# A change to a kernel

A Trainium2 kernel in raw Bass. Each change is traced through the code before it is run; then its result is given, and at the end why.

## The inputs

From the reference program:

~~~python
D_MODEL = 2048
BATCH = 1
SEQ = 256
DEPTH = 1
MEM_LEN = 256
MIX_WIDTH = D_MODEL
POOL_WIDTH = D_MODEL // 4
POOL_WINDOWS = (2, 4, 8, 16)
POOL_GROUP = POOL_WIDTH // len(POOL_WINDOWS)
SWA_HEAD_DIM = 64
SWA_WIDTH = D_MODEL // 2
SWA_HEADS = SWA_WIDTH // SWA_HEAD_DIM
SWA_KV_HEADS = 4
SWA_KV_WIDTH = SWA_KV_HEADS * SWA_HEAD_DIM
WINDOW = 128
BLOCK = 128
ROPE_THETA = 500000.0
ROPE_DIM = SWA_HEAD_DIM // 4
MEM_HEADS = 4
MEM_WIDTH = D_MODEL // 4
MEM_HEAD_DIM = MEM_WIDTH // MEM_HEADS
IN_WIDTH = POOL_WIDTH + SWA_WIDTH + 2 * SWA_KV_WIDTH + MEM_WIDTH
PEER_HEADS = 8
N_KEYS = 128
N_EXPERTS = N_KEYS * N_KEYS
PEER_TOPK = 16
QUERY_DIM = 256
HALF_DIM = QUERY_DIM // 2
PEER_CHUNK = 128
ALPHA = (2.0 * DEPTH) ** 0.25
BETA = (8.0 * DEPTH) ** -0.25
LN_EPS = 1e-5
NEG = -1e30
kernel_name = "hymba_pool_swa_mem_peer_deepnorm"
_drawn_inputs = setup_inputs
def setup_inputs(seed: int = 0) -> dict:
    key = jax.random.key(seed)
    ks = jax.random.split(key, 20)
    f32 = jnp.float32
    L, D = DEPTH, D_MODEL
    nrm = lambda k, shape, scale: jax.random.normal(k, shape, f32) * scale
    return {
        "x": nrm(ks[0], (BATCH, SEQ, D), 1.0),
        "mem": nrm(ks[1], (BATCH, MEM_LEN, D), 1.0),
        "positions": jnp.broadcast_to(jnp.arange(SEQ, dtype=jnp.int32)[None, :], (BATCH, SEQ)),
        "w_in": nrm(ks[2], (L, D, IN_WIDTH), D ** -0.5),
        "w_mem_kv": nrm(ks[3], (L, D, 2 * MEM_WIDTH), D ** -0.5),
        "w_pool": nrm(ks[4], (L, len(POOL_WINDOWS), POOL_GROUP, POOL_GROUP), POOL_GROUP ** -0.5),
        "pool_scale": 1.0 + nrm(ks[5], (L, POOL_WIDTH), 0.02),
        "attn_sinks": nrm(ks[6], (L, SWA_HEADS), 0.5),
        "w_out": nrm(ks[7], (L, MIX_WIDTH, D), BETA * MIX_WIDTH ** -0.5),
        "ln1_g": 1.0 + nrm(ks[8], (L, D), 0.02),
        "ln1_b": nrm(ks[9], (L, D), 0.02),
        "w_peer_q": nrm(ks[10], (L, D, PEER_HEADS * QUERY_DIM), D ** -0.5),
        "sub_keys_1": nrm(ks[11], (L, N_KEYS, HALF_DIM), HALF_DIM ** -0.5),
        "sub_keys_2": nrm(ks[12], (L, N_KEYS, HALF_DIM), HALF_DIM ** -0.5),
        "expert_u": nrm(ks[13], (L, N_EXPERTS, D), D ** -0.5),
        "expert_v": nrm(ks[14], (L, N_EXPERTS, D), BETA),
        "ln2_g": 1.0 + nrm(ks[15], (L, D), 0.02),
        "ln2_b": nrm(ks[16], (L, D), 0.02),
    }
def setup_inputs(seed=0):
    import zlib
    import numpy as np
    out = dict(_drawn_inputs(seed))
    spreads = {}
    factors = {'pool_scale': 3.211, 'attn_sinks': 7.125, 'ln2_g': 2.748, 'ln2_b': 2.902}
    for name, (base, spread) in spreads.items():
        noise = np.random.default_rng([zlib.crc32(name.encode()), seed]).standard_normal(out[name].shape)
        drawn = base * np.exp(spread * noise) if base else spread * noise
        out[name] = __import__('jax').numpy.asarray(drawn.astype(out[name].dtype))
    for name, factor in factors.items():
        out[name] = (out[name] * factor).astype(out[name].dtype)
    return out
~~~

## The kernel

This version passes the check below. Parts that the changes do not touch are left out, as marked.

~~~python
import concourse.bass as bass
from concourse import mybir
from contextlib import ExitStack
F32 = mybir.dt.float32
F32R = mybir.dt.float32r
I32 = mybir.dt.int32
U32 = mybir.dt.uint32
ALU = mybir.AluOpType
ACT = mybir.ActivationFunctionType
AX = mybir.AxisListType
P = 128
D = 2048
S = 256
T = S // P
KC = D // P
POOL_W, SWA_W, KV_W, MEM_W = 512, 1024, 256, 512
WINDOWS = (2, 4, 8, 16)
PAD = WINDOWS[-1]
HEADS, HD = 16, 64
MHEADS, MHD = 4, 128
ROPE = HD // 4
HALF = ROPE // 2
THETA = 500000.0
PHEADS, KEYS, TOPK = 8, 128, 16
PICKS = PHEADS * TOPK
ALPHA = 2.0 ** 0.25
EPS = 1e-5
NEG = -1e30
LOWEST = -3.0e38
PI = 3.14159265358979
ROUND = 12582912.0
TWO_PI = (6.28125, 0.0019350051879882812, 3.0199159819e-07)
COLS = 1024
PAIR = 2
UNITS = KC // PAIR
RAW = 2
SPLIT = 2
RING = 8
PRESET = RING + TOPK
GROUPS = (
# ... lines 41 to 50 left out
def hybrid_layer(nc, x, mem, positions, w_in, w_mem_kv, w_pool, pool_scale, attn_sinks, w_out, ln1_g, ln1_b,
                 w_peer_q, sub_keys_1, sub_keys_2, expert_u, expert_v, ln2_g, ln2_b, out):
    ctx = ExitStack()
    with ctx:
        def sb(name, shape, dt, where=ctx):
            return where.enter_context(nc.sbuf_tensor(name, shape, dt))
        def sem(name):
            return ctx.enter_context(nc.semaphore(name))
        resid = sb("resid", [P, T, D], F32)
        scores_sb = sb("scores_sb", [P, HEADS, S], F32)
        ident = sb("ident", [P, P], F32)
# ... lines 62 to 65 left out
        iota16 = sb("iota16", [P, TOPK], F32)
        ps = ctx.enter_context(nc.psum_tensor("ps", [P, 8, 512], F32))
        mix = ExitStack()
        probs = sb("probs", [P, HEADS, S], F32, mix)
        xT_hi = sb("xT_hi", [P, KC, S], F32R, mix)
        xT_lo = sb("xT_lo", [P, KC, S], F32R, mix)
        yT_hi = sb("yT_hi", [P, KC, S], F32R, mix)
        yT_lo = sb("yT_lo", [P, KC, S], F32R, mix)
# ... lines 74 to 76 left out
        kv = sb("kv", [P, T, 2 * KV_W], F32, mix)
# ... lines 78 to 92 left out
        turns = sb("turns", [P, 2, T, HALF], F32, mix)
# ... lines 94 to 111 left out
        peer = ExitStack()
        rows = [sb(f"rows{i}", [P, D], F32, peer) for i in range(RING)]
        acc = sb("acc", [P, T, D], F32, peer)
        gain2 = sb("gain2", [P, 2, D], F32, peer)
        s12 = sb("s12", [P, 2 * PHEADS, KEYS], F32, peer)
        left = sb("left", [P, 2048], F32, peer)
        cand = sb("cand", [P, PHEADS, TOPK, TOPK], F32, peer)
        hit = sb("hit", [P, PHEADS, TOPK, TOPK], F32, peer)
        top_v = sb("top_v", [P, 2 * PHEADS, TOPK], F32, peer)
        top_i = sb("top_i", [P, 2 * PHEADS, TOPK], U32, peer)
        top_if = sb("top_if", [P, 2 * PHEADS, TOPK], F32, peer)
        best_v = sb("best_v", [P, PHEADS, TOPK], F32, peer)
        best_p = sb("best_p", [P, PHEADS, TOPK], U32, peer)
        digits = sb("digits", [P, 2, PHEADS, TOPK], U32, peer)
        digits_f = sb("digits_f", [P, 2, PHEADS, TOPK], F32, peer)
        chosen = sb("chosen", [P, 2, PHEADS, TOPK], F32, peer)
        experts = sb("experts", [P, T, PICKS], I32, peer)
        window = sb("window", [P, 2, TOPK], I32, peer)
        gate = sb("gate", [P, T, PHEADS, TOPK], F32, peer)
        gate_sum = sb("gate_sum", [P, PHEADS], F32, peer)
        hid = sb("hid", [P, T, PICKS], F32, peer)
        act_h = sb("act_h", [P, T, PICKS], F32, peer)
        weight = sb("weight", [P, T, PICKS], F32, peer)
        peer.close()
        x_in, mem_in, small_in, gain_in, gain2_in, out_done = (
            sem(n) for n in ("x_in", "mem_in", "small_in", "gain_in", "gain2_in", "out_done"))
# ... lines 138 to 145 left out
        dve_step = sem("dve_step")
# ... lines 147 to 152 left out
        keys_turned, keys_out = sem("keys_turned"), sem("keys_out")
        pooled, pool_done = sem("pooled"), sem("pool_done")
        var_ready, std_ready, normed = sem("var_ready"), sem("std_ready"), sem("normed")
        s12_done, s12_out = sem("s12_done"), sem("s12_out")
        routed, gate_in, gate_e = sem("routed"), sem("gate_in"), sem("gate_e")
        window_set = sem("window_set")
        row_in = [sem(f"row_in{i}") for i in range(RING)]
        rows_used = sem("rows_used")
        gelu_done, acc_set = sem("gelu_done"), sem("acc_set")
# ... lines 162 to 169 left out
        def _(sp):
            sp.dma_start(resid[:], x[0].rearrange("(t p) d -> p t d", p=P)).then_inc(x_in, 16)
            sp.dma_start(scores_sb[:].rearrange("p h s -> p (h s)").rearrange("p (t d) -> p t d", t=T),
                         mem[0].rearrange("(t p) d -> p t d", p=P)).then_inc(mem_in, 16)
# ... lines 174 to 191 left out
            for g in range(len(GROUPS)):
                for j in range(UNITS):
                    u = unit_of(g, j)
                    if u >= RAW:
                        sp.wait_ge(w_lo, u - RAW + 1)
                    for c0, src in source(g, j):
                        sp.dma_start(raw[:, u % RAW, :, c0:c0 + src.shape[2]], src).then_inc(w_in_sem[u % RAW], 16)
                if g == OUT0:
                    sp.wait_ge(pt_done, 16)
                    sp.dma_start(probs_flat[:, 0:D], ln1_g[0:1, :].to_broadcast([P, D])).then_inc(gain_in, 16)
                    sp.dma_start(probs_flat[:, D:2 * D], ln1_b[0:1, :].to_broadcast([P, D])).then_inc(gain_in, 16)
            sp.wait_ge(keys_out, 1)
            sp.dma_start(gain2[:, 0, :], ln2_g[0:1, :].to_broadcast([P, D])).then_inc(gain2_in, 16)
            sp.dma_start(gain2[:, 1, :], ln2_b[0:1, :].to_broadcast([P, D])).then_inc(gain2_in, 16)
            for t in range(T):
                sp.wait_ge(normed, T + t + 1)
                sp.dma_start(out[0, t * P:(t + 1) * P, :], acc[:, t, :]).then_inc(out_done, 16)
            sp.wait_ge(out_done, 16 * T)
        def pieces(g):
            return 2 if GROUPS[g][0] == "pool_qm" else 1
# ... lines 212 to 223 left out
        def _(pool):
            nc.gpsimd.memset(ident[:], 0.0).then_inc(consts, 1)
            nc.gpsimd.memset(mask[:], 0.0).then_inc(consts, 1)
            nc.gpsimd.memset(win_a[:], 0.0).then_inc(consts, 1)
            pool.wait_ge(consts, 3)
            nc.gpsimd.affine_select(out=ident[:], in_=ident[:], compare_op=ALU.not_equal, fill=1.0, base=0,
                                    pattern=[[-1, P]], channel_multiplier=1).then_inc(consts, 1)
            nc.gpsimd.affine_select(out=mask[:, 0, :], in_=mask[:, 0, :], compare_op=ALU.is_gt, fill=NEG, base=0,
                                    pattern=[[1, P]], channel_multiplier=-1).then_inc(consts, 1)
            nc.gpsimd.affine_select(out=mask[:, 1, :], in_=mask[:, 1, :], compare_op=ALU.is_ge, fill=NEG, base=0,
                                    pattern=[[-1, P]], channel_multiplier=1).then_inc(consts, 1)
            nc.gpsimd.iota(iota16[:], [[1, TOPK]], base=0, channel_multiplier=0,
                           allow_small_or_imprecise_dtypes=True).then_inc(consts, 1)
            nc.gpsimd.iota(inv_count[:], [[1, PAD]], base=1, channel_multiplier=0,
                           allow_small_or_imprecise_dtypes=True).then_inc(consts, 1)
            for phase in range(2 * T):
                t, table = phase // 2, (expert_u, expert_v)[phase % 2]
                first = phase * PICKS
                pool.wait_ge(routed, t + 1)
                with pool.Fori(0, PHEADS // 2) as i:
                    for half in range(2):
                        pool.wait_ge(rows_used, i * (2 * TOPK) + (first + half * TOPK + RING))
                        nc.gpsimd.tensor_copy(window[:, half, :],
                                              experts[:, t, bass.ds(i * (2 * TOPK) + half * TOPK, TOPK)]
                                              ).then_inc(window_set, 1)
                        pool.wait_ge(window_set, i * 2 + (phase * PHEADS + half + 1))
                        for k in range(TOPK):
                            pool.wait_ge(rows_used, i * (2 * TOPK) + (first + half * TOPK + k + 1 + TOPK))
                            pool.nop(nofuse=True)
                            nc.gpsimd.indirect_dma_start(
                                rows[k % RING][:], None, table[0],
                                bass.IndirectOffsetOnAxis(ap=window[:, half, k:k + 1], axis=0)
                            ).then_inc(row_in[k % RING], 16)
        @block.scalar
        def _(act):
            act.dma_start(pos_i[:], positions[0].rearrange("(t p) -> p t", p=P),
                          allow_slow_non_contiguous=True).then_inc(small_in, 16)
            act.dma_start(scale_sb[:], pool_scale[0].rearrange("(c p) -> p c", p=P),
                          allow_slow_non_contiguous=True).then_inc(small_in, 16)
            act.dma_start(sinks[:], attn_sinks[0:1, :].to_broadcast([P, HEADS])).then_inc(small_in, 16)
            act.dma_start(w_pool_sb[:], w_pool[0].rearrange("g c d -> c g d")).then_inc(small_in, 16)
            act.dma_start(keys_rows[:, 0, :], sub_keys_1[0]).then_inc(small_in, 16)
            act.dma_start(keys_rows[:, 1, :], sub_keys_2[0]).then_inc(small_in, 16)
            def turn_out(first, dst):
                for b in range(KC // 2):
                    act.wait_ge(turned, first + b + 1)
# ... lines 270 to 344 left out
            for t in range(T):
                act.wait_ge(var_ready, t + 1)
                nc.scalar.activation(rstd[:, t, 0:1], rstd[:, t, 1:2], ACT.Sqrt).then_inc(std_ready, 1)
            turn_out(16, xT_hi)
# ... lines 349 to 351 left out
            read_out(PEER1, (0, 2), lambda b: peer_qT[:, 4 + b, :])
            act.wait_ge(keys_turned, 1)
            nc.scalar.activation(keysT[:].rearrange("p a k -> p (a k)"), ps[:, 4, 0:2 * KEYS], ACT.Copy
                                 ).then_inc(keys_out, 1)
            def route(t):
                for b in range(4):
                    act.wait_ge(s12_done, 4 * t + b + 1)
                    if t and b == 0:
                        act.wait_ge(routed, t)
                    nc.scalar.activation(s12[:, 4 * b:4 * b + 4, :].rearrange("p a s -> p (a s)"),
                                         ps[:, 4 * (1 - t) + b, :], ACT.Copy).then_inc(s12_out, 1)
                act.wait_ge(gate_in, t + 1)
                nc.scalar.activation(gate[:, t], gate[:, t], ACT.Exp).then_inc(gate_e, 1)
            def gelu(t):
                act.wait_ge(rows_used, PRESET + (2 * t + 1) * PICKS)
                nc.scalar.activation(act_h[:, t, :], hid[:, t, :], ACT.Gelu).then_inc(gelu_done, 1)
            route(0)
            for t in range(T):
                nc.scalar.activation(acc[:, t, :], resid[:, t, :], ACT.Copy, scale=ALPHA).then_inc(acc_set, 1)
            gelu(0)
            route(1)
            for t in range(T):
                if t:
                    gelu(t)
                act.wait_ge(var_ready, T + t + 1)
                nc.scalar.activation(rstd[:, t, 0:1], rstd[:, t, 1:2], ACT.Sqrt).then_inc(std_ready, 1)
        @block.vector
        def _(dve):
            steps = [0]
            def link(ins):
                steps[0] += 1
                ins.then_inc(dve_step, 1)
                dve.wait_ge(dve_step, steps[0])
            def turn_low(first, hi, lo):
                for b in range(KC // 2):
                    dve.wait_ge(turned_hi, first + b + 1)
# ... lines 388 to 532 left out
            def norm(tile, t, n, gain, shift):
                for c in range(4):
                    last = nc.vector.bn_stats(stats[:, t, c, :], tile[:, 512 * c:512 * (c + 1)])
                link(last)
                link(nc.vector.bn_aggr(moments[:, t, :], stats[:, t].rearrange("p c k -> p (c k)")))
                nc.vector.tensor_scalar(rstd[:, t, 1:2], moments[:, t, 1:2], EPS, None, ALU.add
                                        ).then_inc(var_ready, 1)
                dve.wait_ge(std_ready, n + 1)
                link(nc.vector.reciprocal(rstd[:, t, 2:3], rstd[:, t, 0:1]))
                link(nc.vector.tensor_tensor(rstd[:, t, 3:4], rstd[:, t, 2:3], rstd[:, t, 2:3], ALU.mult))
                link(nc.vector.tensor_tensor(rstd[:, t, 3:4], rstd[:, t, 3:4], rstd[:, t, 1:2], ALU.mult))
                link(nc.vector.tensor_scalar(rstd[:, t, 3:4], rstd[:, t, 3:4], -0.5, 1.5, ALU.mult, ALU.add))
                link(nc.vector.tensor_tensor(rstd[:, t, 2:3], rstd[:, t, 2:3], rstd[:, t, 3:4], ALU.mult))
                link(nc.vector.tensor_scalar(tile, tile, moments[:, t, 0:1], rstd[:, t, 2:3],
                                             ALU.subtract, ALU.mult))
                link(nc.vector.tensor_tensor(tile, tile, gain, ALU.mult))
                nc.vector.tensor_tensor(tile, tile, shift, ALU.add).then_inc(normed, 1)
# ... lines 550 to 559 left out
            def top16(n, values, rest, best, index):
                for r in range(n):
                    last = nc.vector.max(best(r)[:, 0:8], values(r))
                link(last)
                for r in range(n):
                    last = nc.vector.match_replace(rest(r), best(r)[:, 0:8], values(r), LOWEST)
                link(last)
                for r in range(n):
                    last = nc.vector.max(best(r)[:, 8:16], rest(r))
                link(last)
                for r in range(n):
                    nc.vector.max_index(index(r)[:, 0:8], best(r)[:, 0:8], values(r))
                    last = nc.vector.max_index(index(r)[:, 8:16], best(r)[:, 8:16], rest(r))
                link(last)
            def route(t):
                dve.wait_ge(s12_out, 4 * (t + 1))
                left3 = left[:].rearrange("p (r k) -> p r k", k=KEYS)
                top16(2 * PHEADS, lambda r: s12[:, r, :], lambda r: left3[:, r, :],
                      lambda r: top_v[:, r, :], lambda r: top_i[:, r, :])
                nc.vector.tensor_copy(top_if[:], top_i[:])
                tv = top_v[:].rearrange("p (h a) k -> p h a k", a=2)
                link(nc.vector.tensor_tensor(
                    cand[:], tv[:, :, 0, :].unsqueeze(3).to_broadcast([P, PHEADS, TOPK, TOPK]),
                    tv[:, :, 1, :].unsqueeze(2).to_broadcast([P, PHEADS, TOPK, TOPK]), ALU.add))
                left4 = left[:].rearrange("p (h k) -> p h k", k=TOPK * TOPK)
                top16(PHEADS, lambda h: cand[:, h].rearrange("p a b -> p (a b)"), lambda h: left4[:, h, :],
                      lambda h: best_v[:, h, :], lambda h: best_p[:, h, :])
                nc.vector.tensor_tensor(gate[:, t], best_v[:], best_v[:, :, 0:1].to_broadcast([P, PHEADS, TOPK]),
                                        ALU.subtract).then_inc(gate_in, 1)
                nc.vector.tensor_scalar(digits[:, 0], best_p[:], 4, None, ALU.logical_shift_right)
                link(nc.vector.tensor_scalar(digits[:, 1], best_p[:], TOPK - 1, None, ALU.bitwise_and))
                link(nc.vector.tensor_copy(digits_f[:], digits[:]))
                tif = top_if[:].rearrange("p (h a) k -> p h a k", a=2)
                for a in range(2):
                    link(nc.vector.tensor_tensor(
                        hit[:], digits_f[:, a].unsqueeze(3).to_broadcast([P, PHEADS, TOPK, TOPK]),
                        iota16[:].unsqueeze(1).unsqueeze(1).to_broadcast([P, PHEADS, TOPK, TOPK]), ALU.is_equal))
                    link(nc.vector.tensor_tensor(
                        hit[:], hit[:], tif[:, :, a, :].unsqueeze(2).to_broadcast([P, PHEADS, TOPK, TOPK]), ALU.mult))
                    link(nc.vector.reduce_sum(chosen[:, a], hit[:], AX.X))
                nc.vector.scalar_tensor_tensor(out=experts[:, t, :], in0=chosen[:, 0].rearrange("p h k -> p (h k)"),
                                               scalar=float(KEYS), in1=chosen[:, 1].rearrange("p h k -> p (h k)"),
                                               op0=ALU.mult, op1=ALU.add).then_inc(routed, 1)
                dve.wait_ge(gate_e, t + 1)
                link(nc.vector.reduce_sum(gate_sum[:], gate[:, t], AX.X))
                link(nc.vector.reciprocal(gate_sum[:], gate_sum[:]))
                link(nc.vector.tensor_tensor(gate[:, t], gate[:, t],
                                             gate_sum[:].unsqueeze(2).to_broadcast([P, PHEADS, TOPK]), ALU.mult))
            def gathered(i, first, k):
                dve.wait_ge(row_in[k % RING], i * (16 * TOPK // RING) + 16 * ((first + k) // RING + 1))
            route(0)
            for t in range(T):
                first = 2 * t * PICKS
                with dve.Fori(0, PHEADS) as i:
                    for k in range(TOPK):
                        gathered(i, first, k)
                        nc.vector.scalar_tensor_tensor(
                            out=rows[k % RING][:], in0=rows[k % RING][:], scalar=1.0, in1=resid[:, t, :],
                            op0=ALU.mult, op1=ALU.mult,
                            accum_out=hid[:, t, bass.ds(i * TOPK + k, 1)]).then_inc(rows_used, 1)
                if t == 0:
                    route(1)
                dve.wait_ge(gelu_done, t + 1)
                link(nc.vector.tensor_tensor(weight[:, t, :], act_h[:, t, :], gate[:, t].rearrange("p h k -> p (h k)"),
                                             ALU.mult))
                first += PICKS
                dve.wait_ge(acc_set, T)
                with dve.Fori(0, PHEADS) as i:
                    for k in range(TOPK):
                        gathered(i, first, k)
                        dve.wait_ge(rows_used, i * TOPK + (first + k + PRESET))
                        nc.vector.scalar_tensor_tensor(
                            out=acc[:, t, :], in0=rows[k % RING][:], scalar=weight[:, t, bass.ds(i * TOPK + k, 1)],
                            in1=acc[:, t, :], op0=ALU.mult, op1=ALU.add).then_inc(rows_used, 1)
                dve.wait_ge(rows_used, PRESET + first + PICKS)
                dve.wait_ge(gain2_in, 32)
                norm(acc[:, t, :], t, T + t, gain2[:, 0, :], gain2[:, 1, :])
        @block.tensor
        def _(pe):
            def turn(first, src):
                for b in range(KC // 2):
                    if first + b >= 4:
                        pe.wait_ge(turned_lo, first + b - 3)
                    for c in range(2):
                        for t in range(T):
# ... lines 645 to 791 left out
            pe.wait_ge(evac, n_evac[PEER1 + 1])
            pe.wait_ge(keys_out, 1)
            scT = scores_sb[:]
            for t in range(T):
# ... lines 796 to 802 left out
_INS = ["x", "mem", "positions", "w_in", "w_mem_kv", "w_pool", "pool_scale", "attn_sinks", "w_out", "ln1_g", "ln1_b",
        "w_peer_q", "sub_keys_1", "sub_keys_2", "expert_u", "expert_v", "ln2_g", "ln2_b"]
def kernel(**inputs):
# ... lines 806 to 810 left out
    for name in _INS:
        a = np.ascontiguousarray(inputs[name])
        arrays[name] = a
        args.append(nc.dram_tensor(name, a.shape, mybir.dt.from_np(a.dtype), kind="ExternalInput").ap())
    args.append(nc.dram_tensor("out", (1, S, D), F32, kind="ExternalOutput").ap())
# ... lines 816 to 819 left out
~~~

## The check

Each version is built for the chip and then run in the instruction-level simulator with its race detector on. The run must end, and the outputs must be finite and agree with the reference within bounds. A version can fail by a data race, a semaphore race, a deadlock, NaN or inf, wrong values, a read of memory that it has not written, or a refusal by the build. The simulator fills memory that was never written with NaN and refuses most reads of bytes that still belong to an earlier tile. The race detector takes semaphore waits and drains, with what follows from them, as order. Queue order serves between TensorE's matmuls and transposes, except in the row-tile case below; on another engine it does not order a compute instruction's write after an earlier compute instruction's read, whatever the distance. It also counts as data races, when nothing orders them, two engines on one PSUM bank and 32-partition quadrant, reads included; two matmuls from different row tiles of one tiling mode into one bank and quadrant; and two Pool instructions in which different Q7 cores both read or both write the same 16 partitions, the cores being counted from each operand's start partition. A wait on an engine's compute instruction covers its earlier compute instructions. Most reads of SBUF or PSUM bytes last written under another tensor's name are refused, padding included.

## Change 1, to the kernel above

~~~diff
--- before.py
+++ after.py
@@ -35,8 +35,20 @@
 UNITS = KC // PAIR
 RAW = 2
 SPLIT = 2
-RING = 8
+RING = 4
 PRESET = RING + TOPK
+STEPS = 4
+STEP_H = PHEADS // STEPS
+CH = 512
+DCH = 3
+DENSE = DCH * CH
+TAIL = D - DENSE
+BLOCKS = KEYS
+VRAW = 4
+VSPLIT = 4
+VRING = 4
+VPRESET = 2 * VRING
+ONES = 16
 GROUPS = (
     ("q", "RR"),
     ("kv", "R"),
@@ -57,15 +69,15 @@
         def sem(name):
             return ctx.enter_context(nc.semaphore(name))
         resid = sb("resid", [P, T, D], F32)
-        scores_sb = sb("scores_sb", [P, HEADS, S], F32)
         ident = sb("ident", [P, P], F32)
         keysT = sb("keysT", [P, 2, KEYS], F32)
         stats = sb("stats", [P, T, 4, 6], F32)
         moments = sb("moments", [P, T, 2], F32)
         rstd = sb("rstd", [P, T, 4], F32)
-        iota16 = sb("iota16", [P, TOPK], F32)
+        iota = sb("iota", [P, KEYS], F32)
         ps = ctx.enter_context(nc.psum_tensor("ps", [P, 8, 512], F32))
         mix = ExitStack()
+        scores_sb = sb("scores_sb", [P, HEADS, S], F32, mix)
         probs = sb("probs", [P, HEADS, S], F32, mix)
         xT_hi = sb("xT_hi", [P, KC, S], F32R, mix)
         xT_lo = sb("xT_lo", [P, KC, S], F32R, mix)
@@ -110,28 +122,44 @@
         kmT_banks, qmT_banks, peer_qT = by_bank(kmT), by_bank(qmT), by_bank(scores_sb)
         mix.close()
         peer = ExitStack()
-        rows = [sb(f"rows{i}", [P, D], F32, peer) for i in range(RING)]
-        acc = sb("acc", [P, T, D], F32, peer)
-        gain2 = sb("gain2", [P, 2, D], F32, peer)
-        s12 = sb("s12", [P, 2 * PHEADS, KEYS], F32, peer)
-        left = sb("left", [P, 2048], F32, peer)
-        cand = sb("cand", [P, PHEADS, TOPK, TOPK], F32, peer)
-        hit = sb("hit", [P, PHEADS, TOPK, TOPK], F32, peer)
-        top_v = sb("top_v", [P, 2 * PHEADS, TOPK], F32, peer)
-        top_i = sb("top_i", [P, 2 * PHEADS, TOPK], U32, peer)
-        top_if = sb("top_if", [P, 2 * PHEADS, TOPK], F32, peer)
-        best_v = sb("best_v", [P, PHEADS, TOPK], F32, peer)
-        best_p = sb("best_p", [P, PHEADS, TOPK], U32, peer)
-        digits = sb("digits", [P, 2, PHEADS, TOPK], U32, peer)
-        digits_f = sb("digits_f", [P, 2, PHEADS, TOPK], F32, peer)
-        chosen = sb("chosen", [P, 2, PHEADS, TOPK], F32, peer)
         experts = sb("experts", [P, T, PICKS], I32, peer)
+        tails = sb("tails", [P, T, PICKS], I32, peer)
+        chosen = sb("chosen", [P, T, 2, PHEADS, TOPK], F32, peer)
         window = sb("window", [P, 2, TOPK], I32, peer)
+        tail_window = sb("tail_window", [P, 2, VRING], I32, peer)
         gate = sb("gate", [P, T, PHEADS, TOPK], F32, peer)
         gate_sum = sb("gate_sum", [P, PHEADS], F32, peer)
         hid = sb("hid", [P, T, PICKS], F32, peer)
-        act_h = sb("act_h", [P, T, PICKS], F32, peer)
         weight = sb("weight", [P, T, PICKS], F32, peer)
+        part_u = ExitStack()
+        pairT = sb("pairT", [P, T, 3, P], F32, part_u)
+        key_hot = sb("key_hot", [P, ONES, KEYS], F32, part_u)
+        weight_hot = sb("weight_hot", [P, ONES, KEYS], F32, part_u)
+        rows = [sb(f"rows{i}", [P, D], F32, part_u) for i in range(RING)]
+        part_u.close()
+        v_lo_sb = sb("v_lo_sb", [P, VSPLIT, CH], F32R, peer)
+        a_lo_sb = sb("a_lo_sb", [P, 2, S], F32R, peer)
+        a_hi_sb = sb("a_hi_sb", [P, 2, S], F32R, peer)
+        v_hi_sb = sb("v_hi_sb", [P, VSPLIT, CH], F32R, peer)
+        v_raw = sb("v_raw", [P, VRAW, DENSE], F32, peer)
+        tail_rows = [sb(f"tail_rows{i}", [P, TAIL], F32, peer) for i in range(VRING)]
+        part_r = ExitStack()
+        s12 = sb("s12", [P, T, 2 * PHEADS, KEYS], F32, part_r)
+        left = sb("left", [P, 4 * KEYS], F32, part_r)
+        cand = sb("cand", [P, STEP_H, TOPK, TOPK], F32, part_r)
+        hit = sb("hit", [P, STEP_H, TOPK, TOPK], F32, part_r)
+        top_v = sb("top_v", [P, 2 * STEP_H, TOPK], F32, part_r)
+        top_i = sb("top_i", [P, 2 * STEP_H, TOPK], U32, part_r)
+        top_if = sb("top_if", [P, 2 * STEP_H, TOPK], F32, part_r)
+        best_v = sb("best_v", [P, STEP_H, TOPK], F32, part_r)
+        best_p = sb("best_p", [P, STEP_H, TOPK], U32, part_r)
+        digits = sb("digits", [P, 2, STEP_H, TOPK], U32, part_r)
+        digits_f = sb("digits_f", [P, 2, STEP_H, TOPK], F32, part_r)
+        part_r.close()
+        part_a = ExitStack()
+        spread = sb("spread", [P, KEYS, S], F32, part_a)
+        part_a.close()
+        gain2 = sb("gain2", [P, 2, D], F32, peer)
         peer.close()
         x_in, mem_in, small_in, gain_in, gain2_in, out_done = (
             sem(n) for n in ("x_in", "mem_in", "small_in", "gain_in", "gain2_in", "out_done"))
@@ -158,7 +186,18 @@
         window_set = sem("window_set")
         row_in = [sem(f"row_in{i}") for i in range(RING)]
         rows_used = sem("rows_used")
-        gelu_done, acc_set = sem("gelu_done"), sem("acc_set")
+        gelu_done, weighted = sem("gelu_done"), sem("weighted")
+        pair_turned, pair_out = sem("pair_turned"), sem("pair_out")
+        hot_key, hot_weight = sem("hot_key"), sem("hot_weight")
+        built = sem("built")
+        spread_out = sem("spread_out")
+        v_in = [sem(f"v_in{i}") for i in range(VRAW)]
+        v_hi = sem("v_hi")
+        v_lo = sem("v_lo")
+        v_used = sem("v_used")
+        tail_in = [sem(f"tail_in{i}") for i in range(VRING)]
+        tails_used = sem("tails_used")
+        tail_set = sem("tail_set")
         turns_ready, sines = sem("turns_ready"), sem("sines")
         n_evac = [0]
         for _, kinds in GROUPS:
@@ -200,12 +239,19 @@
                     sp.wait_ge(pt_done, 16)
                     sp.dma_start(probs_flat[:, 0:D], ln1_g[0:1, :].to_broadcast([P, D])).then_inc(gain_in, 16)
                     sp.dma_start(probs_flat[:, D:2 * D], ln1_b[0:1, :].to_broadcast([P, D])).then_inc(gain_in, 16)
-            sp.wait_ge(keys_out, 1)
-            sp.dma_start(gain2[:, 0, :], ln2_g[0:1, :].to_broadcast([P, D])).then_inc(gain2_in, 16)
-            sp.dma_start(gain2[:, 1, :], ln2_b[0:1, :].to_broadcast([P, D])).then_inc(gain2_in, 16)
+            sp.wait_ge(rows_used, PRESET + T * PICKS)
+            for part, (b0, b1) in enumerate(((0, 24), (24, BLOCKS // VRAW))):
+                with sp.Fori(b0, b1) as i:
+                    for k in range(VRAW):
+                        sp.wait_ge(v_lo, i * (VRAW * DCH) + DCH * (k + 1))
+                        sp.dma_start(v_raw[:, k, :], expert_v[0, bass.ds(i * (VRAW * P) + k * P, P), 0:DENSE]
+                                     ).then_inc(v_in[k], 16)
+                if part == 0:
+                    sp.dma_start(gain2[:, 0, :], ln2_g[0:1, :].to_broadcast([P, D])).then_inc(gain2_in, 16)
+                    sp.dma_start(gain2[:, 1, :], ln2_b[0:1, :].to_broadcast([P, D])).then_inc(gain2_in, 16)
             for t in range(T):
                 sp.wait_ge(normed, T + t + 1)
-                sp.dma_start(out[0, t * P:(t + 1) * P, :], acc[:, t, :]).then_inc(out_done, 16)
+                sp.dma_start(out[0, t * P:(t + 1) * P, :], resid[:, t, :]).then_inc(out_done, 16)
             sp.wait_ge(out_done, 16 * T)
         def pieces(g):
             return 2 if GROUPS[g][0] == "pool_qm" else 1
@@ -232,28 +278,46 @@
                                     pattern=[[1, P]], channel_multiplier=-1).then_inc(consts, 1)
             nc.gpsimd.affine_select(out=mask[:, 1, :], in_=mask[:, 1, :], compare_op=ALU.is_ge, fill=NEG, base=0,
                                     pattern=[[-1, P]], channel_multiplier=1).then_inc(consts, 1)
-            nc.gpsimd.iota(iota16[:], [[1, TOPK]], base=0, channel_multiplier=0,
+            nc.gpsimd.iota(iota[:], [[1, KEYS]], base=0, channel_multiplier=0,
                            allow_small_or_imprecise_dtypes=True).then_inc(consts, 1)
             nc.gpsimd.iota(inv_count[:], [[1, PAD]], base=1, channel_multiplier=0,
                            allow_small_or_imprecise_dtypes=True).then_inc(consts, 1)
-            for phase in range(2 * T):
-                t, table = phase // 2, (expert_u, expert_v)[phase % 2]
-                first = phase * PICKS
-                pool.wait_ge(routed, t + 1)
+            for t in range(T):
+                first = t * PICKS
                 with pool.Fori(0, PHEADS // 2) as i:
+                    pool.wait_ge(routed, i + (STEPS * t + 1))
                     for half in range(2):
                         pool.wait_ge(rows_used, i * (2 * TOPK) + (first + half * TOPK + RING))
                         nc.gpsimd.tensor_copy(window[:, half, :],
                                               experts[:, t, bass.ds(i * (2 * TOPK) + half * TOPK, TOPK)]
                                               ).then_inc(window_set, 1)
-                        pool.wait_ge(window_set, i * 2 + (phase * PHEADS + half + 1))
+                        pool.wait_ge(window_set, i * 2 + (t * PHEADS + half + 1))
                         for k in range(TOPK):
                             pool.wait_ge(rows_used, i * (2 * TOPK) + (first + half * TOPK + k + 1 + TOPK))
                             pool.nop(nofuse=True)
                             nc.gpsimd.indirect_dma_start(
-                                rows[k % RING][:], None, table[0],
+                                rows[k % RING][:], None, expert_u[0],
                                 bass.IndirectOffsetOnAxis(ap=window[:, half, k:k + 1], axis=0)
                             ).then_inc(row_in[k % RING], 16)
+            tail_table = expert_v[0].rearrange("e (c n) -> (e c) n", n=TAIL)
+            pool.wait_ge(routed, STEPS * T + T)
+            pool.wait_ge(rows_used, PRESET + T * PICKS)
+            for t in range(T):
+                with pool.Fori(0, PICKS // (2 * VRING)) as i:
+                    for half in range(2):
+                        n0 = t * PICKS + half * VRING
+                        pool.wait_ge(tails_used, i * (2 * VRING) + (n0 + VRING))
+                        nc.gpsimd.tensor_copy(tail_window[:, half, :],
+                                              tails[:, t, bass.ds(i * (2 * VRING) + half * VRING, VRING)]
+                                              ).then_inc(tail_set, 1)
+                        pool.wait_ge(tail_set, i * 2 + (2 * t * (PICKS // (2 * VRING)) + half + 1))
+                        for k in range(VRING):
+                            pool.wait_ge(tails_used, i * (2 * VRING) + (n0 + k + 1 + VRING))
+                            pool.nop(nofuse=True)
+                            nc.gpsimd.indirect_dma_start(
+                                tail_rows[k][:], None, tail_table,
+                                bass.IndirectOffsetOnAxis(ap=tail_window[:, half, k:k + 1], axis=0)
+                            ).then_inc(tail_in[k], 16)
         @block.scalar
         def _(act):
             act.dma_start(pos_i[:], positions[0].rearrange("(t p) -> p t", p=P),
@@ -353,26 +417,41 @@
             act.wait_ge(keys_turned, 1)
             nc.scalar.activation(keysT[:].rearrange("p a k -> p (a k)"), ps[:, 4, 0:2 * KEYS], ACT.Copy
                                  ).then_inc(keys_out, 1)
-            def route(t):
+            act.sem_inc(spread_out, 4)
+            for t in range(T):
                 for b in range(4):
                     act.wait_ge(s12_done, 4 * t + b + 1)
-                    if t and b == 0:
-                        act.wait_ge(routed, t)
-                    nc.scalar.activation(s12[:, 4 * b:4 * b + 4, :].rearrange("p a s -> p (a s)"),
+                    nc.scalar.activation(s12[:, t, 4 * b:4 * b + 4, :].rearrange("p a s -> p (a s)"),
                                          ps[:, 4 * (1 - t) + b, :], ACT.Copy).then_inc(s12_out, 1)
-                act.wait_ge(gate_in, t + 1)
+            for t in range(T):
+                act.wait_ge(gate_in, STEPS * (t + 1))
                 nc.scalar.activation(gate[:, t], gate[:, t], ACT.Exp).then_inc(gate_e, 1)
-            def gelu(t):
-                act.wait_ge(rows_used, PRESET + (2 * t + 1) * PICKS)
-                nc.scalar.activation(act_h[:, t, :], hid[:, t, :], ACT.Gelu).then_inc(gelu_done, 1)
-            route(0)
-            for t in range(T):
-                nc.scalar.activation(acc[:, t, :], resid[:, t, :], ACT.Copy, scale=ALPHA).then_inc(acc_set, 1)
-            gelu(0)
-            route(1)
-            for t in range(T):
-                if t:
-                    gelu(t)
+            for t in range(T):
+                act.wait_ge(rows_used, PRESET + (t + 1) * PICKS)
+                nc.scalar.activation(weight[:, t, :], hid[:, t, :], ACT.Gelu).then_inc(gelu_done, 1)
+                act.wait_ge(pair_turned, t + 1)
+                nc.scalar.activation(pairT[:, t].rearrange("p a s -> p (a s)"), ps[:, t, 0:3 * P], ACT.Copy
+                                     ).then_inc(pair_out, 1)
+                with act.Fori(0, P // 16) as i:
+                    for q in range(4):
+                        act.wait_ge(built, i * 16 + (ONES + P * t + 4 * q + 4))
+                        act.nop(nofuse=True)
+                        nc.scalar.activation(
+                            spread[:, :, bass.ds(i * 16 + (P * t + 4 * q), 4)].rearrange("p k s -> p s k"),
+                            ps[:, 4 + q, :].rearrange("p (s k) -> p s k", s=4), ACT.Copy).then_inc(spread_out, 1)
+            act.wait_ge(spread_out, 4 + S // 4)
+            with act.Fori(0, BLOCKS // VRAW) as i:
+                for k in range(VRAW):
+                    act.wait_ge(v_used, i * (VRAW * DCH) + (DCH * k + 1))
+                    act.nop(nofuse=True)
+                    nc.scalar.activation(a_hi_sb[:, k % 2, :], spread[:, bass.ds(i * VRAW + k, 1), :].rearrange(
+                        "p a s -> p (a s)"), ACT.Copy).then_inc(v_hi, 1)
+                    act.wait_ge(v_in[k], i * 16 + 16)
+                    for c in range(DCH):
+                        act.wait_ge(v_used, i * (VRAW * DCH) + (DCH * k + c + 1))
+                        nc.scalar.activation(v_hi_sb[:, (DCH * k + c) % VSPLIT, :],
+                                             v_raw[:, k, c * CH:(c + 1) * CH], ACT.Copy).then_inc(v_hi, 1)
+            for t in range(T):
                 act.wait_ge(var_ready, T + t + 1)
                 nc.scalar.activation(rstd[:, t, 0:1], rstd[:, t, 1:2], ACT.Sqrt).then_inc(std_ready, 1)
         @block.vector
@@ -557,6 +636,8 @@
             split(PEER1)
             read_out(PEER1, (1, 3), lambda b: peer_qT[:, 4 + b, :])
             dve.sem_inc(rows_used, PRESET)
+            dve.sem_inc(v_lo, VRAW * DCH)
+            dve.sem_inc(tails_used, VPRESET)
             def top16(n, values, rest, best, index):
                 for r in range(n):
                     last = nc.vector.max(best(r)[:, 0:8], values(r))
@@ -571,20 +652,23 @@
                     nc.vector.max_index(index(r)[:, 0:8], best(r)[:, 0:8], values(r))
                     last = nc.vector.max_index(index(r)[:, 8:16], best(r)[:, 8:16], rest(r))
                 link(last)
-            def route(t):
-                dve.wait_ge(s12_out, 4 * (t + 1))
+            def route(t, step):
+                n = STEPS * t + step
+                heads = slice(STEP_H * step, STEP_H * (step + 1))
+                dve.wait_ge(s12_out, n + 1)
                 left3 = left[:].rearrange("p (r k) -> p r k", k=KEYS)
-                top16(2 * PHEADS, lambda r: s12[:, r, :], lambda r: left3[:, r, :],
+                top16(2 * STEP_H, lambda r: s12[:, t, 2 * STEP_H * step + r, :], lambda r: left3[:, r, :],
                       lambda r: top_v[:, r, :], lambda r: top_i[:, r, :])
                 nc.vector.tensor_copy(top_if[:], top_i[:])
                 tv = top_v[:].rearrange("p (h a) k -> p h a k", a=2)
-                link(nc.vector.tensor_tensor(
-                    cand[:], tv[:, :, 0, :].unsqueeze(3).to_broadcast([P, PHEADS, TOPK, TOPK]),
-                    tv[:, :, 1, :].unsqueeze(2).to_broadcast([P, PHEADS, TOPK, TOPK]), ALU.add))
+                wide = [P, STEP_H, TOPK, TOPK]
+                link(nc.vector.tensor_tensor(cand[:], tv[:, :, 0, :].unsqueeze(3).to_broadcast(wide),
+                                             tv[:, :, 1, :].unsqueeze(2).to_broadcast(wide), ALU.add))
                 left4 = left[:].rearrange("p (h k) -> p h k", k=TOPK * TOPK)
-                top16(PHEADS, lambda h: cand[:, h].rearrange("p a b -> p (a b)"), lambda h: left4[:, h, :],
+                top16(STEP_H, lambda h: cand[:, h].rearrange("p a b -> p (a b)"), lambda h: left4[:, h, :],
                       lambda h: best_v[:, h, :], lambda h: best_p[:, h, :])
-                nc.vector.tensor_tensor(gate[:, t], best_v[:], best_v[:, :, 0:1].to_broadcast([P, PHEADS, TOPK]),
+                nc.vector.tensor_tensor(gate[:, t, heads], best_v[:],
+                                        best_v[:, :, 0:1].to_broadcast([P, STEP_H, TOPK]),
                                         ALU.subtract).then_inc(gate_in, 1)
                 nc.vector.tensor_scalar(digits[:, 0], best_p[:], 4, None, ALU.logical_shift_right)
                 link(nc.vector.tensor_scalar(digits[:, 1], best_p[:], TOPK - 1, None, ALU.bitwise_and))
@@ -592,48 +676,103 @@
                 tif = top_if[:].rearrange("p (h a) k -> p h a k", a=2)
                 for a in range(2):
                     link(nc.vector.tensor_tensor(
-                        hit[:], digits_f[:, a].unsqueeze(3).to_broadcast([P, PHEADS, TOPK, TOPK]),
-                        iota16[:].unsqueeze(1).unsqueeze(1).to_broadcast([P, PHEADS, TOPK, TOPK]), ALU.is_equal))
+                        hit[:], digits_f[:, a].unsqueeze(3).to_broadcast(wide),
+                        iota[:, 0:TOPK].unsqueeze(1).unsqueeze(1).to_broadcast(wide), ALU.is_equal))
                     link(nc.vector.tensor_tensor(
-                        hit[:], hit[:], tif[:, :, a, :].unsqueeze(2).to_broadcast([P, PHEADS, TOPK, TOPK]), ALU.mult))
-                    link(nc.vector.reduce_sum(chosen[:, a], hit[:], AX.X))
-                nc.vector.scalar_tensor_tensor(out=experts[:, t, :], in0=chosen[:, 0].rearrange("p h k -> p (h k)"),
-                                               scalar=float(KEYS), in1=chosen[:, 1].rearrange("p h k -> p (h k)"),
+                        hit[:], hit[:], tif[:, :, a, :].unsqueeze(2).to_broadcast(wide), ALU.mult))
+                    link(nc.vector.reduce_sum(chosen[:, t, a, heads], hit[:], AX.X))
+                picks = experts[:, t, :].rearrange("p (h k) -> p h k", h=PHEADS)[:, heads]
+                nc.vector.scalar_tensor_tensor(out=picks, in0=chosen[:, t, 0, heads],
+                                               scalar=float(KEYS), in1=chosen[:, t, 1, heads],
                                                op0=ALU.mult, op1=ALU.add).then_inc(routed, 1)
+            def tails_of(t):
+                first_key, second = (chosen[:, t, a].rearrange("p h k -> p (h k)") for a in range(2))
+                link(nc.vector.scalar_tensor_tensor(out=weight[:, t, :], in0=first_key, scalar=float(KEYS),
+                                                    in1=second, op0=ALU.mult, op1=ALU.add))
+                nc.vector.tensor_scalar(tails[:, t, :], weight[:, t, :], float(D // TAIL), float(D // TAIL - 1),
+                                        ALU.mult, ALU.add).then_inc(routed, 1)
+            def gathered(i, first, k, turn):
+                dve.wait_ge(row_in[k % RING], i * (16 * turn // RING) + 16 * ((first + k) // RING + 1))
+            def hidden(t, k, col):
+                nc.vector.scalar_tensor_tensor(
+                    out=rows[k % RING][:], in0=rows[k % RING][:], scalar=1.0, in1=resid[:, t, :],
+                    op0=ALU.mult, op1=ALU.mult, accum_out=hid[:, t, bass.ds(col, 1)]).then_inc(rows_used, 1)
+            def weights(t):
                 dve.wait_ge(gate_e, t + 1)
                 link(nc.vector.reduce_sum(gate_sum[:], gate[:, t], AX.X))
                 link(nc.vector.reciprocal(gate_sum[:], gate_sum[:]))
                 link(nc.vector.tensor_tensor(gate[:, t], gate[:, t],
                                              gate_sum[:].unsqueeze(2).to_broadcast([P, PHEADS, TOPK]), ALU.mult))
-            def gathered(i, first, k):
-                dve.wait_ge(row_in[k % RING], i * (16 * TOPK // RING) + 16 * ((first + k) // RING + 1))
-            route(0)
-            for t in range(T):
-                first = 2 * t * PICKS
-                with dve.Fori(0, PHEADS) as i:
-                    for k in range(TOPK):
-                        gathered(i, first, k)
-                        nc.vector.scalar_tensor_tensor(
-                            out=rows[k % RING][:], in0=rows[k % RING][:], scalar=1.0, in1=resid[:, t, :],
-                            op0=ALU.mult, op1=ALU.mult,
-                            accum_out=hid[:, t, bass.ds(i * TOPK + k, 1)]).then_inc(rows_used, 1)
-                if t == 0:
-                    route(1)
                 dve.wait_ge(gelu_done, t + 1)
-                link(nc.vector.tensor_tensor(weight[:, t, :], act_h[:, t, :], gate[:, t].rearrange("p h k -> p (h k)"),
-                                             ALU.mult))
-                first += PICKS
-                dve.wait_ge(acc_set, T)
-                with dve.Fori(0, PHEADS) as i:
-                    for k in range(TOPK):
-                        gathered(i, first, k)
-                        dve.wait_ge(rows_used, i * TOPK + (first + k + PRESET))
-                        nc.vector.scalar_tensor_tensor(
-                            out=acc[:, t, :], in0=rows[k % RING][:], scalar=weight[:, t, bass.ds(i * TOPK + k, 1)],
-                            in1=acc[:, t, :], op0=ALU.mult, op1=ALU.add).then_inc(rows_used, 1)
-                dve.wait_ge(rows_used, PRESET + first + PICKS)
-                dve.wait_ge(gain2_in, 32)
-                norm(acc[:, t, :], t, T + t, gain2[:, 0, :], gain2[:, 1, :])
+                nc.vector.tensor_tensor(weight[:, t, :], weight[:, t, :], gate[:, t].rearrange("p h k -> p (h k)"),
+                                        ALU.mult).then_inc(weighted, 1)
+            def scatter_rows(i, t, k):
+                if k % 8 == 0:
+                    dve.wait_ge(built, i * TOPK + (t * P + k + 8))
+                    nc.vector.tensor_tensor(
+                        key_hot[:, k % ONES:k % ONES + 8, :], iota[:].unsqueeze(1).to_broadcast([P, 8, KEYS]),
+                        pairT[:, t, 1, bass.ds(i * TOPK + k, 8)].unsqueeze(2).to_broadcast([P, 8, KEYS]),
+                        ALU.is_equal).then_inc(hot_key, 1)
+                nc.vector.tensor_scalar(weight_hot[:, k % ONES, :], iota[:],
+                                        pairT[:, t, 0, bass.ds(i * TOPK + k, 1)],
+                                        pairT[:, t, 2, bass.ds(i * TOPK + k, 1)],
+                                        ALU.is_equal, ALU.mult).then_inc(hot_weight, 1)
+            head_steps = [(t, step) for t in range(T) for step in range(STEPS)]
+            for h in range(PHEADS):
+                route(*head_steps[h])
+                with dve.Fori(0, 2) as i:
+                    for k in range(TOPK // 2):
+                        gathered(i, h * TOPK, k, TOPK // 2)
+                        hidden(0, k, i * (TOPK // 2) + (h * TOPK + k))
+            for t in range(T):
+                tails_of(t)
+            weights(0)
+            dve.wait_ge(pair_out, 1)
+            with dve.Fori(0, PHEADS) as i:
+                for k in range(TOPK):
+                    gathered(i, PICKS, k, TOPK)
+                    hidden(1, k, i * TOPK + k)
+                    scatter_rows(i, 0, k)
+            weights(1)
+            dve.wait_ge(rows_used, PRESET + T * PICKS)
+            link(nc.vector.tensor_scalar(resid[:, :, DENSE:], resid[:, :, DENSE:], ALPHA, None, ALU.mult))
+            dve.wait_ge(pair_out, 2)
+            with dve.Fori(0, PHEADS) as i:
+                for k in range(TOPK):
+                    scatter_rows(i, 1, k)
+            dve.wait_ge(built, ONES + S)
+            dve.wait_ge(spread_out, 4 + S // 4)
+            half = BLOCKS // VRAW // T
+            for t in range(T):
+                with dve.Fori(0, half) as i:
+                    for k in range(VRAW):
+                        b = VRAW * half * t + k
+                        dve.wait_ge(v_hi, i * (VRAW * (DCH + 1)) + ((DCH + 1) * b + 1))
+                        nc.vector.tensor_tensor(a_lo_sb[:, k % 2, :], spread[:, bass.ds(i * VRAW + b, 1), :].rearrange(
+                            "p a s -> p (a s)"), a_hi_sb[:, k % 2, :].bitcast(F32), ALU.subtract)
+                        for c in range(DCH):
+                            dve.wait_ge(v_hi, i * (VRAW * (DCH + 1)) + ((DCH + 1) * b + c + 2))
+                            slot = (DCH * k + c) % VSPLIT
+                            nc.vector.tensor_tensor(v_lo_sb[:, slot, :], v_raw[:, k, c * CH:(c + 1) * CH],
+                                                    v_hi_sb[:, slot, :].bitcast(F32), ALU.subtract).then_inc(v_lo, 1)
+                        for q in range(2 * k, 2 * k + 2):
+                            n = t * PICKS + q
+                            dve.wait_ge(tail_in[q % VRING], i * (2 * VRAW * 16 // VRING) + 16 * (n // VRING + 1))
+                            dve.wait_ge(tails_used, i * (2 * VRAW) + (n + VPRESET))
+                            nc.vector.scalar_tensor_tensor(
+                                out=resid[:, t, DENSE:], in0=tail_rows[q % VRING][:],
+                                scalar=weight[:, t, bass.ds(i * (2 * VRAW) + q, 1)], in1=resid[:, t, DENSE:],
+                                op0=ALU.mult, op1=ALU.add).then_inc(tails_used, 1)
+            dve.wait_ge(tails_used, VPRESET + T * PICKS)
+            dve.wait_ge(v_used, VSPLIT + DCH * BLOCKS)
+            dve.wait_ge(gain2_in, 32)
+            for t in range(T):
+                for c in range(DCH):
+                    cols = resid[:, t, c * CH:(c + 1) * CH]
+                    last = nc.vector.scalar_tensor_tensor(out=cols, in0=cols, scalar=ALPHA, in1=ps[:, DCH * t + c, :],
+                                                          op0=ALU.mult, op1=ALU.add)
+                link(last)
+                norm(resid[:, t, :], t, T + t, gain2[:, 0, :], gain2[:, 1, :])
         @block.tensor
         def _(pe):
             def turn(first, src):
@@ -800,6 +939,44 @@
                                                 scT[:, r, t * P:(t + 1) * P], keysT[:, r % 2, :],
                                                 start=True, stop=True)
                     last.then_inc(s12_done, 1)
+            pe.sem_inc(built, ONES)
+            pe.sem_inc(v_used, VSPLIT)
+            pe.wait_ge(s12_out, 8)
+            for t in range(T):
+                pe.wait_ge(weighted, t + 1)
+                for a in range(3):
+                    src = chosen[:, t, a].rearrange("p h k -> p (h k)") if a < 2 else weight[:, t, :]
+                    last = nc.tensor.transpose(ps[:, t, a * P:(a + 1) * P], src, ident[:])
+                last.then_inc(pair_turned, 1)
+                with pe.Fori(0, P // 16) as i:
+                    for k in range(16):
+                        n = t * P + k
+                        if k % 4 == 0:
+                            pe.wait_ge(spread_out, i * 4 + (n // 4 + 1))
+                        if k % 8 == 0:
+                            pe.wait_ge(hot_key, i * 2 + (n // 8 + 1))
+                        pe.wait_ge(hot_weight, i * 16 + (n + 1))
+                        nc.tensor.matmul(ps[:, 4 + k // 4, (k % 4) * P:(k % 4 + 1) * P], key_hot[:, k % ONES, :],
+                                         weight_hot[:, k % ONES, :], start=True, stop=True).then_inc(built, 1)
+            pe.wait_ge(spread_out, 4 + S // 4)
+            def blocks(i, first, final):
+                for k in range(VRAW):
+                    for c in range(DCH):
+                        n = DCH * k + c
+                        pe.wait_ge(v_lo, i * (VRAW * DCH) + (VRAW * DCH + n + 1))
+                        for t in range(T):
+                            ah, al = (v[:, k % 2, t * P:(t + 1) * P] for v in (a_hi_sb, a_lo_sb))
+                            vh, vl = v_hi_sb[:, n % VSPLIT, :], v_lo_sb[:, n % VSPLIT, :]
+                            o = ps[:, DCH * t + c, :]
+                            nc.tensor.matmul(o, ah, vh, start=first and k == 0, stop=False)
+                            nc.tensor.matmul(o, ah, vl, start=False, stop=False)
+                            last = nc.tensor.matmul(o, al, vh, start=False, stop=final and k == VRAW - 1)
+                        last.then_inc(v_used, 1)
+            turns = BLOCKS // VRAW
+            blocks(0, True, False)
+            with pe.Fori(1, turns - 1) as i:
+                blocks(i, False, False)
+            blocks(turns - 1, False, True)
 _INS = ["x", "mem", "positions", "w_in", "w_mem_kv", "w_pool", "pool_scale", "attn_sinks", "w_out", "ln1_g", "ln1_b",
         "w_peer_q", "sub_keys_1", "sub_keys_2", "expert_u", "expert_v", "ln2_g", "ln2_b"]
 def kernel(**inputs):
~~~

### Trace

1. Diff in order.
- Constants: `RING` 8 to 4, so `PRESET` = 20; new `STEPS` 4, `STEP_H` 2, `CH` 512, `DCH` 3, `VRAW`/`VSPLIT`/`VRING` 4, `ONES` 16.
- Tensors: `scores_sb` moves from the kernel-long context into `mix`; `iota16` becomes `iota` with 128 columns.
- Peer buffers: new `tails`, `tail_window`, `spread`, `v_*`, `a_*`, `tail_rows`. `part_u`, `part_r` and `part_a` alias other buffers; `acc` and `act_h` go.
- Semaphores: `acc_set` goes; `weighted`, `built`, `spread_out`, `v_*`, `tail*`, `hot_*`, `pair_*` come.
- SP: streams `expert_v` blocks into `v_raw`, loads `gain2` mid-way, stores from `resid`.
- Pool: gathers only `expert_u` rows, then 512-wide tails of `expert_v`.
- ACT: copies out s12, Exp, Gelu into `weight`, pairT and spread copies, hi parts.
- DVE: `route` in eight steps interleaved with `hidden`, then `tails_of`, `weights`, `scatter_rows`, lo parts, tail accumulation, norm.
- PE: transposes into banks 0 and 1, one-hot products into banks 4 to 7, dense sum into banks 0 to 5.

2. Space. Kernel-long: 16384 + 512 + 1024 + 192 + 16 + 32 + 512 = 18672 bytes. Peer head, `experts` to `weight`: 1024 + 1024 + 2048 + 128 + 32 + 1024 + 32 + 1024 + 1024 = 7360. `v_lo_sb` to `tail_rows`: 8192 + 2048 + 2048 + 8192 + 24576 + 8192 = 53248. `spread` is 128·256·4 = 131072. The sum is 210352. The Trainium skill's SBUF page leaves about 208 KiB on trn2, so it fits by about 2,500 bytes.

3. Do the aliases inside peer collide? `part_u` is 3072 + 8192 + 8192 + 32768 = 52224 bytes and ends 1024 before `spread`, so `rows` and `pairT` stay clear of it. `v_raw` sits at 20480 to 45056 of that region and `rows` at 19456 to 52224. SP waits `rows_used` ≥ PRESET + 256, all hidden products, so that closes. `tail_rows` has the same wait on Pool. `v_hi_sb` and `a_hi_sb` lie over the one-hot buffers; ACT first waits `spread_out` ≥ 68, which needs every `built`. `part_r` lies under `spread`, first written after one-hot builds that follow all routes on DVE. Closed.

4. Is `gain2` over `spread` safe? It covers keys 0 to 15. SP's last wait before it is i = 23, k = 3: `v_lo` ≥ 276 + 12 = 288, that is 276 real increments, so block 91 is finished, DVE reads included, and ACT's `a_hi_sb` copies precede them through `v_hi`. Closed.

5. `scores_sb` now opens `mix` right after `iota`, and `experts` opens peer at the same base once `mix` is closed. It is 16·256·4 = 16384 bytes, head r at 1024·r, with the t = 1 half at +512. `chosen` starts at 2048, so `chosen[:, 0, 1, 0:2]` is at 2560 to 2688: r = 2, columns 128 to 160. PE reads those as `scT[:, r, t * P:(t + 1) * P]` for t = 1, in the group that makes `s12_done` 5. What holds DVE back? `route(0, 0)` waits `dve.wait_ge(s12_out, n + 1)` = 1, reached from `s12_done` 1. Later `link` waits concern DVE alone. The write of `chosen` at h = 0 therefore has no order after PE's t = 1 read. Likewise `gate[:, 0, 0:2]` at 4256 lies in r = 4, read for `s12_done` 2. This is a write-after-read between engines without a semaphore. It rests on the allocator reusing the base, which the size sum forces in practice. The loop head is left out, but ACT's waits fix the increment order.

6. Gather ring. h = 0, i = 0, k = 0: `row_in[0]` ≥ 16; k = 4: 32. i = 1 adds 16·8/4 = 32, giving 48 for k = 0, the ninth row. For t = 1, first = 128, `row_in[0]` ≥ 16·33, right after 32 uses. Pool at k = 0 of t = 0 waits `rows_used` ≥ 17 with 20 preset, and at k = 4 waits 21, the release of slot 0. Window copies at half = 1 wait 16 + 4 = 20 and write the other half; at i = 1 half 0 the wait is 36, sixteen rows used, so the old offsets are consumed. Counts agree.

7. Who owns `weight[:, 0, :]`? `act_h` is gone and three instructions now write it. DVE after the head loop runs `tails_of(0)`: `scalar_tensor_tensor(out=weight[:, t, :], in0=first_key ...)`, then `tensor_scalar(tails[:, t, :], weight[:, t, :] ...)`. ACT writes `activation(weight[:, t, :], hid[:, t, :], ACT.Gelu)`. ACT's waits before it for t = 0 are `gate_in` ≥ 4 and ≥ 8, `s12_done`, and `rows_used` ≥ 20 + 128 = 148. `gate_in` reaches 8 in `route(1, 3)` at h = 7. `rows_used` reaches 148 at the final `hidden(0, ...)` of h = 7, which comes before `tails_of(0)` in DVE's stream. ACT is therefore released before DVE issues the scratch write.

8. Could another line order them? `tails_of` increments only `routed`, which ACT does not wait on here; `link` is on `dve_step`, waited on by DVE. DVE waits `gelu_done` ≥ 1 only inside `weights(0)`, after both `tails_of` calls. ACT's Gelu write and DVE's write of the same 512 bytes are unordered, and so is DVE's read for `tails`. Depending on timing, Gelu values could become tail offsets or be overwritten by expert numbers. For t = 1 the Gelu waits 276, after `tails_of(1)` in DVE's stream, so only t = 0 is open.

9. Remaining counts. PE's first one-hot product waits `spread_out` ≥ 1 of 4 preset, `hot_key` 1, `hot_weight` 1; k = 4 waits 2, k = 12 waits 4, and t = 0, i = 1, k = 0 waits 5, the first real copy. ACT's first copy needs `built` 16 + 4 = 20, four products. DVE at k = 0 waits `built` ≥ 8, at i = 1 ≥ 24, eight products done. The dense loop: PE's first wait is `v_lo` 13, one real increment; ACT's slot wait for c = 1 of block 1 is `v_used` 5 over 4 preset, the release of slot 0. No cycle.

10. Dense sums use six whole banks, one accumulation group each, with start only in block 0. The dense matmul operands are F32R in pairs. Transposes in banks 0 and 1 are read before `pair_out`, and the wait on `spread_out` 68 follows on PE. Pool touches no PSUM.

11. Weighing. The arithmetic, rings and space hold. Two unordered accesses remain: peer buffers over `scores_sb` while PE may still read it, met first, and Gelu against `tails_of(0)` in `weight[:, 0, :]`, which depends on no allocator detail. Both lack order on every schedule, so the forecast is that the detector reports a data race.

Verdict before the run: it fails with a data race (chance of passing: 4 in 100).

### Result

The version failed with a data race.

~~~text
RaceCondition: Single-core race (core 0)
WRITE(gate) without proper synchronization with prior op READ(scores_sb) which is PE instruction #2407, but this WRITE is only synchronized with PE instructions through #2406.
Prior Instruction I-6853 :  PE Matmult out=[dt.float32@ps_set+2560:[[4096, 128], [1, 128]]] in=[dt.float32@keysT_set:[[256, 128], [1, 128]], dt.float32@scores_sb_set+1024:[[4096, 128], [1, 128]]] start_tensor_calc=True stop_tensor_calc=True tile_size=(128, 128) tile_position=(0, 0) 
Current Instruction I-2129 : DVE TensorTensor wait:S[dve_step]>=59 out=[dt.float32@gate_set:[[256, 128], [1, 32]]] in=[dt.float32@best_v_set:[[32, 128], [1, 32]], dt.float32@best_v_set:[[32, 128], [16, 2], [0, 16]]] op=AluOpType.subtract  update:S[gate_in]++1
~~~

## Trying a fix

Step 5 found it: the gate write is `gate[:, 0, 0:2]`, and PE's `scores_sb_set+1024` is r = 4, t = 0, read for `s12_done` 2. The wait must cover all eight groups. Steps 7 and 8's `weight[:, 0, :]` fault is mended too.

~~~diff
--- before.py
+++ after.py
@@ -428,4 +428,5 @@
                 nc.scalar.activation(gate[:, t], gate[:, t], ACT.Exp).then_inc(gate_e, 1)
             for t in range(T):
+                act.wait_ge(routed, STEPS * T + t + 1)
                 act.wait_ge(rows_used, PRESET + (t + 1) * PICKS)
                 nc.scalar.activation(weight[:, t, :], hid[:, t, :], ACT.Gelu).then_inc(gelu_done, 1)
@@ -654,7 +655,6 @@
                 link(last)
             def route(t, step):
-                n = STEPS * t + step
                 heads = slice(STEP_H * step, STEP_H * (step + 1))
-                dve.wait_ge(s12_out, n + 1)
+                dve.wait_ge(s12_out, 4 * T)
                 left3 = left[:].rearrange("p (r k) -> p r k", k=KEYS)
                 top16(2 * STEP_H, lambda r: s12[:, t, 2 * STEP_H * step + r, :], lambda r: left3[:, r, :],
~~~

`s12_out` reaches 8 without any printed DVE route, so waiting for 8 orders every `scores_sb` read before the peer writes and should not deadlock. `routed` reaches 9 and 10 in `tails_of`, before DVE waits `gelu_done`, so Gelu follows both the scratch write and its read, again without a cycle. Space is unchanged. The remaining risk is a left-out line or another alias hidden behind the first race; the recounted rings make passing likely. Chance of passing: 80 in 100.

The patched version passed the check.

The run confirms the two waits together; no run tested either alone, and the patched version was not run on a chip. They cure both faults. "The wait must cover all eight groups" asks too much: the buffers from `experts` to `weight` end at 7360, within r = 7, so a wait that covers `s12_done` 6 orders their first writes, with `n + 1` kept for the routes whose own scores need more. The buffers that lie over the rest of `scores_sb` are written only after PE's wait for `s12_out` 8. The patch gives up the overlap of the first route steps with later score products. For the fault in `weight`, scratch apart from it would also serve.

## Why change 1 failed

The rule is that two engines touching the same bytes, one of them writing, need a semaphore wait between them, and the detector takes semaphore waits as order. Before the change `scores_sb` lay in the kernel-long context, so no peer buffer shared its bytes, and Gelu wrote `act_h`. The Trainium skill's overview calls unsynchronised access to one memory a real hazard. Whether PE would really still be reading on a chip, after DVE's long `top16` chains, is not run.

The trace in hindsight. The forecast was right, and step 5 decided it. It worked out `chosen` first, but also placed `gate`, which is the reported pair. The message settles its doubt about the allocator reusing the base.

The recounts hold: 210352 bytes, `v_lo` 288, `row_in` 48, `built` 20.

The second fault, of steps 7 and 8, follows from the code, but the first run stopped earlier and did not show it. The patched version orders it with the wait on `routed`, so no run shows that fault by itself.

To carry over. When a kernel-long tensor moves into a scope whose bytes later buffers reuse, compute the byte offsets and check that each early writer waits for the last read of the bytes it overwrites, not just the first group. When a result buffer also becomes scratch, check the other engine's write to it.
